# A change to a kernel

A Trainium2 kernel in raw Bass. Each change is traced through the code before it is run; then its result is given, and at the end why.

## The inputs

From the reference program:

~~~python
D_MODEL = 2048
BATCH = 1
SEQ = 256
DEPTH = 1
GRID_W = 64
CTX_LEN = 256
GLA_HEADS = 4
GLA_DK = 128
GLA_DV = 256
GLA_KEY_WIDTH = GLA_HEADS * GLA_DK
GLA_VAL_WIDTH = GLA_HEADS * GLA_DV
GATE_RANK = 16
GATE_TAU = 16.0
CHUNK = 64
FOURIER_GROUPS = 4
FOURIER_GROUP_DIM = 256
FOURIER_WIDTH = FOURIER_GROUPS * FOURIER_GROUP_DIM
N_BRANCHES = 2
D_FF = 4 * D_MODEL
N_MOD = 6
EPS = 1e-6
POS_TEMP = 10000.0
IN_SPLIT_WIDTHS = (GLA_KEY_WIDTH, GLA_KEY_WIDTH, GLA_VAL_WIDTH, GLA_VAL_WIDTH,
                   GATE_RANK, GATE_RANK, FOURIER_WIDTH, N_BRANCHES * D_MODEL)
IN_WIDTH = (2 * GLA_KEY_WIDTH + 2 * GLA_VAL_WIDTH + 2 * GATE_RANK
            + FOURIER_WIDTH + N_BRANCHES * D_MODEL)
HEAD_DIM = 128
D_MIX = D_MODEL
W_A = 6 * HEAD_DIM
W_B = 6 * HEAD_DIM
N_POOL_GROUPS = 4
POOL_WINDOWS = (2, 4, 8, 16)
G_C = HEAD_DIM
W_C = N_POOL_GROUPS * G_C
D_IN_TOT = 3 * W_A + 2 * W_B + W_C
K_SHORT = 3
K_CONFORMER = 31
K_FFN = 3
D_FF_2 = 5632
RMS_EPS = 1e-6
def setup_inputs(seed=0):
    out = dict(first_inputs(seed))
    for name, value in second_inputs(seed + 1).items():
        if name != "x":
            out[name + "_2"] = value
    return out
def setup_inputs(seed=0):
    import zlib
    import numpy as np
    out = dict(_drawn_inputs(seed))
    spreads = {}
    factors = {'ctx': 3.048,
     'c_ctx': 4.659,
     'norm1_g': 2.803,
     'b_lr_f': 7.175,
     'b_lr_b': 8.0,
     'gla_norm_g': 7.379,
     'conv_b_bias_2': 5.937,
     'ln_b_bias_2': 8.0,
     'conv_ffn_bias_2': 6.973,
     'norm2_g': 4.602}
    for name, (base, spread) in spreads.items():
        noise = np.random.default_rng([zlib.crc32(name.encode()), seed]).standard_normal(out[name].shape)
        drawn = base * np.exp(spread * noise) if base else spread * noise
        out[name] = __import__('jax').numpy.asarray(drawn.astype(out[name].dtype))
    for name, factor in factors.items():
        out[name] = (out[name] * factor).astype(out[name].dtype)
    return out
~~~

## The kernel

This version passes the check below. Parts that the changes do not touch are left out, as marked.

~~~python
import concourse.bass as bass
from concourse import mybir
from contextlib import ExitStack
P = 128
D = 2048
NT = 256
KT = D // P
GC = 512
NSLOT = 4
MODS = 6
HEADS, DK, DV = 4, 128, 256
KEYW, VALW, RANK = HEADS * DK, HEADS * DV, 16
# ... lines 13 to 29 left out
FT = FF2 // P
PROWS = [("c", KT), ("c_ctx", KT), ("b_mod", MODS * KT), ("norm1_g", KT), ("norm2_g", KT),
         ("final_norm_g", KT), ("norm_mix_pre_2", KT), ("norm_mix_post_2", KT), ("norm_ffn_pre_2", KT),
         ("norm_ffn_post_2", KT), ("gla_norm_g", DV // P), ("conv_a_w_2", 3 * TA),
# ... lines 34 to 37 left out
    COL[_name] = _n
    _n += _rows
NPARAM = _n
# ... lines 41 to 47 stand in the diff
    def inside(self, i, uses, frees):
        return Turns([a + i * uses for a in self.u], [a + i * b for a, b in zip(self.f, frees)])
    def passed(self, n, uses, frees):
        self.u = [a + n * uses for a in self.u]
        self.f = [a + n * b for a, b in zip(self.f, frees)]
def build(nc, ins, out):
# ... lines 54 to 57 left out
    with ctx:
# ... lines 59 to 72 left out
        hh = sb("hh", [P, KT, NT], f32r)
        hl = sb("hl", [P, KT, NT], f32r)
        tmp = sb("tmp", [P, 2, 4 * NT])
# ... lines 76 to 85 left out
        mpre = sb("mpre", [P, 2, 2, KT])
        mods = sb("mods", [P, 4 * KT])
        a2 = sb("a2", [P, KT])
        fixed = sb("fixed", [P, 4, 16])
        oss = sb("oss", [P, 2, 2 * HEADS])
        (stage_x, posT, ch, cl, lab, keb, tq, state, dft, mh, ml) = overlay(
            "region_a", 32768,
            [("stage_x", [P, 2, D], f32), ("posT", [P, KT, NT], f32)],
            [("ch", [P, KT, NT], f32r), ("cl", [P, KT, NT], f32r)],
            [("lab", [P, 2, KEYW], f32), ("keb", [P, 2, KEYW], f32), ("tq", [P, 2, KEYW], f32),
             ("state", [P, 2, HEADS, DV], f32), ("dft", [P, 2, 2 * NT], f32)],
            [("mh", [P, KT, NT], f32r), ("ml", [P, KT, NT], f32r)])
        (xT, kiT, qdT, sT, wlr, lrn, lrT, dec, con2, yfh, yfl, xT2) = overlay(
            "region_x", 16384,
            [("xT", [P, KT, NT], f32)],
# ... lines 101 to 104 left out
            [("xT2", [P, KT, NT], f32)])
        (stage_c, ctxT, csig, qn, kn, vn, un, ckn, cvn, oh, ol, sg, osb, pbuf, uT, cacc, yT, up1, up2, outn) = overlay(
            "region_b", 36864,
            [("stage_c", [P, 2, D], f32), ("ctxT", [P, KT, NT], f32),
             ("csig", [P, 2, KT], f32)],
# ... lines 110 to 114 left out
            [("yT", [P, KT, NT], f32), ("up1", [P, 4, NT], f32), ("up2", [P, 4, NT], f32)],
            [("outn", [P, 2, D], f32)])
        spill = nc.dram_tensor("spill", [P, KT * NT], f32, kind="Internal").ap()
# ... lines 118 to 125 left out
        tiles = lambda ap: ap.rearrange("p (t n) -> p t n", n=NT)
        pcol = lambda name, i=0, n=1: par[:, COL[name] + i:COL[name] + i + n]
        raw_full = [sem(f"raw_full{s}") for s in range(NSLOT)]
        hi_done = [sem(f"hi_done{s}") for s in range(NSLOT)]
        lo_done = [sem(f"lo_done{s}") for s in range(NSLOT)]
# ... lines 131 to 137 stand in the diff
            sg_a mt_ok mhi_ok mlo_ok x_back sg_v relu_ok rsq_ok hhi_ok hid_ok
            bsig_ok tap_ok a_ok mxh_ok mxl_ok pooled_ok pool_ps pool_sb pw_in ln_d ln_sq ln_ps ln_rt
            ln_z ln_sg vt_ok ct_ok cd_ok gs_ok gm_ok fhi_ok fid_ok gate_ok mrg_ok tap2_ok gu_ok out_ps out_sb stored""".split()
        S = {n: sem(n) for n in names}
# ... lines 142 to 152 left out
        def conv_hi(act, st, slots, width=GC, after3=False):
            for s, j, _ in pieces(slots):
                hi_piece(act, st, s, j, width, after3)
        def hi_piece(act, st, s, j, width=GC, after3=False):
# ... lines 157 to 160 left out
            if not (isinstance(st.u[o], int) and st.u[o] == 0):
                act.wait_ge(used[o], 2 * st.u[o] - 1 + j)
            if after3 and s == 1:
                act.wait_ge(used[s], 2 * st.u[s] - 1 + j)
            nc.scalar.activation(whi[:, r, :, 0:width], raw[:, s, 2 * j:2 * j + 2, 0:width],
                                 ACT.Copy).then_inc(hi_done[s], 1)
            if j == 1:
                st.u[s] = st.u[s] + 1
        def conv_lo(dve, st, slots, width=GC, behind=None):
            for s, j, _ in pieces(slots):
# ... lines 171 to 186 left out
        def group_done(eng, st, slots=4):
            eng.wait_ge(used[slots - 1], 2 * st.u[slots - 1])
        def mm_feature(pe, st, i, hi, lo, frees, slots=4, first=0, ntile=4, into=None, ready=None,
                       which=None, free=None):
            which = range(slots) if which is None else which
            if free:
                pe.wait_ge(*free)
            else:
                pe.wait_ge(acc_free[i], st.f[i])
            for n, s in enumerate(which):
                if ready:
                    ready(n)
                for j in range(2):
                    r = (2 * s + j) % 4
                    pe.wait_ge(lo_done[s], 2 * st.u[s] + j + 1)
                    for k in range(2):
                        kt = first + 4 * n + 2 * j + k
                        for t in range(ntile):
                            dst = acc[i][:, t * NT:(t + 1) * NT]
                            cols = slice(t * P, (t + 1) * P)
                            begin = kt == first and t % 2 == 0
                            nc.tensor.matmul(dst, whi[:, r, k, cols], hi[:, kt, :], start=begin, stop=False,
                                             skip_group_check=True)
                            nc.tensor.matmul(dst, whi[:, r, k, cols], lo[:, kt, :], start=False, stop=False,
                                             skip_group_check=True)
                            last = nc.tensor.matmul(dst, wlo[:, r, k, cols], hi[:, kt, :], start=False,
                                                    stop=kt == first + 4 * len(which) - 1,
                                                    skip_group_check=True)
                    last.then_inc(used[s], 1)
                st.u[s] = st.u[s] + 1
            st.f[i] = st.f[i] + frees
        def mod_piece(pe, st, i, s, j):
# ... lines 219 to 222 left out
            for k in range(2):
                kt = 4 * s + 2 * j + k
# ... lines 225 to 227 left out
            last.then_inc(used[s], 1)
# ... lines 229 to 232 left out
        def mod_turn(pe, n, i):
            pe.wait_ge(S["mrow_ok"], n + 1)
# ... lines 235 to 238 left out
        def mod_row(dve, st, i):
            group_done(dve, st)
            nc.vector.tensor_copy(mrow[:, :], acc[i][0:4, 0:GC]).then_inc(S["mrow_ok"], 1)
# ... lines 242 to 265 left out
        def mod_ticks_act(act, st, ticks, count):
            for _ in range(count):
                _, _, s, j = ticks.step()
# ... lines 269 to 277 left out
        def mm_token(pe, st, i, width, with_ctx, ready=None):
# ... lines 279 to 283 left out
            for s in range(4):
                if ready:
                    ready(s)
                for j in range(2):
                    r = (2 * s + j) % 4
                    pe.wait_ge(lo_done[s], 2 * st.u[s] + j + 1)
                    for k in range(2):
                        kt = 4 * s + 2 * j + k
# ... lines 292 to 299 left out
                    last.then_inc(used[s], 1)
# ... lines 301 to 319 left out
        def norm_squares(act, k, src):
            for q in range(4):
                n = 4 * k + q
                if n >= 2:
                    act.wait_ge(S["ms_ok"], n - 1)
                nc.scalar.activation(tiles(tmp[:, q % 2, :]), src[:, 4 * q:4 * q + 4, :], ACT.Square)\
                    .then_inc(S["sq_ok"], 1)
        def norm_sums(pe, k, bank):
            for q in range(4):
                pe.wait_ge(S["sq_ok"], 4 * k + q + 1)
                for t in range(4):
                    last = nc.tensor.matmul(bank[:, 0:NT], ones[:, :], tmp[:, q % 2, t * NT:(t + 1) * NT],
                                            start=q + t == 0, stop=q + t == 6)
                last.then_inc(S["ms_ok"], 1)
        def norm_root(act, k, bank, n=D, e=0):
            act.wait_ge(S["ms_ok"], 4 * k + 4)
            if k:
                act.wait_ge(S["rs_ok"], k)
            nc.scalar.activation(root[:, :], bank[:, 0:NT], ACT.Sqrt, bias=eps[:, e:e + 1],
                                 scale=1.0 / n).then_inc(S["rt_ok"], 1)
        def norm_rstd(dve, k):
            dve.wait_ge(S["rt_ok"], k + 1)
# ... lines 342 to 383 stand in the diff
            rows = tmp[:, 0, 0:NPB * P].rearrange("p (b n) -> p b n", b=NPB)
            for name, n in PROWS:
# ... lines 386 to 397 left out
            for c0, width, _ in TOKEN:
# ... lines 399 to 444 left out
        @block.gpsimd
        def _(pool):
# ... lines 447 to 460 stand in the diff
        @block.scalar
        def _(act):
# ... lines 463 to 472 left out
            nc.scalar.activation(csig[:, :, :], pcol("c", 0, 2 * KT).rearrange("p (v k) -> p v k", v=2),
                                 ACT.Sigmoid).then_inc(S["csig_ok"], 1)
            act.wait_ge(S["csil_ok"], 1)
            nc.scalar.activation(cv[:, :, 0:2], csil[:, :, :].rearrange("p v k -> p k v"), ACT.Copy)\
# ... lines 477 to 479 left out
            for q in range(4):
                act.wait_ge(S["xt_ps"], 5 + q)
                nc.scalar.activation(ctxT[:, 4 * q:4 * q + 4, :], tiles(mp[q % 2][:, :]), ACT.Copy)\
                    .then_inc(S["ct_sb"], 1)
            act.wait_ge(S["xt_sb"], 4)
            act.wait_ge(S["eps_ok"], 3)
            norm_squares(act, 0, xT)
            act.wait_ge(S["ct_sb"], 4)
            norm_squares(act, 1, ctxT)
            norm_root(act, 0, mp[0])
            norm_root(act, 1, mp[1])
            C = lambda *a, **k: conv_hi(act, *a, **k)
            with act.Fori(0, 3) as g:
                it = st.inside(g, 2, (0, 0))
                for b in range(2):
# ... lines 495 to 502 stand in the diff
                    group_done(act, st)
                    src = mp[n % 2][:, :].rearrange("p (t n) -> p t n", t=2)
                    if c0 == C_LR:
                        act.wait_ge(S["spill_ok"], 16)
# ... lines 507 to 509 left out
                        for t in range(2):
                            last = nc.scalar.activation(dst[:, t], src[:, t], ACT.Copy)
                    else:
                        dst = ckn[:, :, :] if c0 == C_K else cvn[:, :, c0 - C_V:c0 - C_V + GC]
                        last = nc.scalar.activation(dst, src, ACT.Copy)
# ... lines 515 to 519 left out
            for m, (src, d, t) in enumerate(SCANS):
# ... lines 521 to 527 left out
                nc.scalar.activation(tq[:, 0, :], tq[:, 0, :], ACT.Exp, scale=-1.0).then_inc(S["a_self"], 1)
# ... lines 529 to 543 left out
                if src:
                    act.wait_ge(S["qkT_ps"], l + 1)
                    nc.scalar.activation(kiT[:, :], mp[0][:, GC:2 * GC], ACT.Copy).then_inc(S["qkT_sb"], 1)
# ... lines 547 to 560 left out
            nc.scalar.activation(oss[:, 1, :], oss[:, 0, :], ACT.Sqrt, bias=eps[:, 0:1], scale=1.0 / DV)\
                .then_inc(S["ort_ok"], 1)
            for g in range(FGROUPS):
# ... lines 564 to 567 left out
                nc.scalar.activation(pbuf[:, :, 0:NT], pv[:, :, 0:NT], ACT.Copy)
                nc.scalar.activation(pbuf[:, :, NT:2 * NT], pv[:, :, NT:2 * NT], ACT.Copy, scale=-1.0)\
# ... lines 570 to 572 left out
                nc.scalar.activation(yfh[:, 2 * g:2 * g + 2, :], tiles(mp[1][:, 0:2 * NT]), ACT.Copy)\
                    .then_inc(S["yhi_ok"], 1)
                tick(T_FFT)
            for g in range(2):
                split_ahead(C, st)
                group_done(act, st)
                nc.scalar.activation(sg[:, 4 * g:4 * g + 4, :], tiles(acc[(7 + g) % 2][:, :]), ACT.Sigmoid)\
                    .then_inc(S["sg_a"], 1)
            for q in range(2):
                act.wait_ge(S["ot_ok"], q + 1)
                nc.scalar.activation(oh[:, 4 * q:4 * q + 4, :], tiles(tmp[:, q, :]), ACT.Copy)\
                    .then_inc(S["ohi_ok"], 1)
            act.wait_ge(S["olo_ok"], 2)
            with act.Fori(0, 4) as j:
                it = st.inside(j, 3, (0, 0))
                act.wait_ge(S["mlo_ok"], j + 1)
                for i in range(2):
                    split_ahead(C, it)
                    group_done(act, it)
# ... lines 592 to 598 stand in the diff
            with act.Fori(0, 4) as g:
                split_ahead(C, st.inside(g, 1, (0, 0)))
            st.passed(4, 1, (0, 0))
            all_read(act, F_OUT)
# ... lines 603 to 609 stand in the diff
                for g in range(4):
                    n = 4 * c + g
                    split_ahead(C, it)
                    group_done(act, it)
                    nc.scalar.activation(tmp[:, 0, :], acc[g % 2][:, :], ACT.Relu).then_inc(S["relu_ok"], 1)
                    act.wait_ge(S["rsq_ok"], n + 1)
                    nc.scalar.activation(mh[:, 4 * g:4 * g + 4, :], tiles(tmp[:, 1, :]), ACT.Copy)\
                        .then_inc(S["hhi_ok"], 1)
                for g in range(4):
                    split_ahead(C, it)
            st.passed(MLP_CHUNKS, 8, (0, 0))
            all_read(act, F_MLP)
            norm_squares(act, 3, xT2)
            norm_root(act, 3, mp[0])
# ... lines 624 to 630 stand in the diff
                    split_ahead(C, it)
            st.passed(2, 2, (0, 0))
            all_read(act, F_UB)
            nc.scalar.activation(uT[:, 24:30, :], uT[:, 24:30, :], ACT.Sigmoid).then_inc(S["bsig_ok"], 1)
            with act.Fori(0, 2) as g:
                it = st.inside(g, 2, (0, 0))
                for b in range(2):
                    split_ahead(C, it)
            st.passed(2, 2, (0, 0))
            split_ahead(C, st, width=C2_B - 4 * GC)
            tf = tmp[:, :, :].rearrange("p a n -> p (a n)")
            act.wait_ge(S["a_ok"], 1)
            nc.scalar.activation(mh[:, 0:TA, :], uT[:, 12:12 + TA, :], ACT.Copy).then_inc(S["mxh_ok"], 1)
            act.wait_ge(S["pool_ps"], 1)
            for t in range(TC):
                last = nc.scalar.activation(uT[:, 30 + t, :], mp[0][:, t * NT:(t + 1) * NT], ACT.Copy,
                                            scale=pcol("pool_scale_2", t))
            last.then_inc(S["pool_sb"], 1)
            act.wait_ge(S["pool_sb"], 1)
            nc.scalar.activation(mh[:, TA + TB:KT, :], uT[:, 30:34, :], ACT.Copy).then_inc(S["mxh_ok"], 1)
# ... lines 651 to 654 left out
            nc.scalar.activation(root[:, :], mp[1][:, GC:GC + NT], ACT.Sqrt, bias=eps[:, 1:2], scale=1.0 / WB)\
                .then_inc(S["ln_rt"], 1)
            act.wait_ge(S["ln_d"], 2)
            for t in range(TB):
                last = nc.scalar.activation(uT[:, 24 + t, :], uT[:, 24 + t, :], ACT.Identity,
                                            bias=pcol("ln_b_bias_2", t), scale=pcol("ln_b_gain_2", t))
# ... lines 661 to 665 left out
            nc.scalar.activation(mh[:, TA:TA + TB, :], uT[:, 24:30, :], ACT.Copy).then_inc(S["mxh_ok"], 1)
            with act.Fori(0, 4) as g:
                split_ahead(C, st.inside(g, 1, (0, 0)))
            st.passed(4, 1, (0, 0))
            all_read(act, F_OUT2)
            norm_squares(act, 5, yT)
            norm_root(act, 5, mp[0])
# ... lines 673 to 679 stand in the diff
                    split_ahead(C, it, **(kw if v else {}))
                    group_done(act, it)
                    up = (up1, up2)[v]
                    for t in range(4):
                        col = 16 * c + 4 * p + t + FT * v
                        last = nc.scalar.activation(
                            up[:, t, :], acc[v][:, t * NT:(t + 1) * NT], ACT.Identity,
                            bias=par[:, ds(COL["conv_ffn_bias_2"] + col, 1)],
                            scale=par[:, ds(COL["conv_ffn_w_2"] + 4 * FT + col, 1)])
                    last.then_inc(S["ct_ok"], 1)
                    act.wait_ge(S["cd_ok"], 2 * n + v + 1)
                    if v == 0:
                        nc.scalar.activation(tiles(tmp[:, 0, :]), up1[:, :, :], ACT.Sigmoid)\
                            .then_inc(S["gs_ok"], 1)
                    else:
                        act.wait_ge(S["gm_ok"], n + 1)
                        nc.scalar.activation(mh[:, 4 * p:4 * p + 4, :], tiles(tmp[:, 1, :]), ACT.Copy)\
                            .then_inc(S["fhi_ok"], 1)
            with act.Fori(0, 2) as c:
# ... lines 699 to 701 left out
                for g in range(4):
                    split_ahead(C, it)
# ... lines 704 to 706 left out
            for g in range(4):
                split_ahead(C, st, slots=3, last=g == 3, after3=True)
# ... lines 709 to 712 left out
        def _(dve):
            st = Turns()
            seen = [0]
            def own(ins):
# ... lines 717 to 724 stand in the diff
            conv_lo(dve, st, (0, 1))
            dve.wait_ge(S["par_ps"], 1)
# ... lines 727 to 729 left out
            nc.vector.tensor_tensor(csil[:, :, :], pcol("c", 0, 2 * KT).rearrange("p (v k) -> p v k", v=2),
# ... lines 731 to 735 left out
            C = lambda *a, **k: conv_lo(dve, *a, **k)
            def mod_evac(it, n, i):
                C(it, (2, 3))
                if not isinstance(n, int) or n:
                    mod_out(dve, n - 1, 1 - i)
                C(it, (0, 1))
# ... lines 742 to 745 left out
            for q in range(4):
                dve.wait_ge(S["xt_ps"], q + 1)
                nc.vector.tensor_tensor(xT[:, 4 * q:4 * q + 4, :], tiles(mp[q % 2][:, :]),
# ... lines 749 to 757 left out
            all_read(dve, (4, 4))
            for v in range(2):
# ... lines 760 to 767 stand in the diff
                split_ahead(C, st, width=width, nwidth=NEXT_W[n])
                group_done(dve, st)
# ... lines 770 to 785 left out
            dve.wait_ge(S["spill_ok"], 16)
# ... lines 787 to 789 left out
            for m, (src, d, t) in enumerate(SCANS):
# ... lines 791 to 843 left out
            for t in range(2):
                for h in range(HEADS):
                    n = t * HEADS + h
                    part = osb[:, t, h * DV:(h + 1) * DV]
                    last = nc.vector.tensor_scalar(part, part, oss[:, 0, n:n + 1], None, ALU.mult)
            last.then_inc(S["ons_ok"], 1)
            for g in range(FGROUPS):
                tick(T_FFT)
                dve.wait_ge(S["yhi_ok"], g + 1)
                nc.vector.tensor_tensor(yfl[:, 2 * g:2 * g + 2, :], tiles(mp[1][:, 0:2 * NT]),
# ... lines 854 to 858 left out
            for g in range(2):
                split_ahead(C, st)
                group_done(dve, st)
                i = (7 + g) % 2
                dve.wait_ge(S["sg_a"], g + 1)
                nc.vector.tensor_tensor(sg[:, 4 * g:4 * g + 4, :], tiles(acc[i][:, :]),
                                        sg[:, 4 * g:4 * g + 4, :], ALU.mult).then_inc(S["sg_v"], 1)
            dve.wait_ge(S["sg_v"], 2)
            for q in range(2):
                dve.wait_ge(S["oT_ps"], q + 1)
                for t in range(4):
                    i = 4 * q + t
                    last = nc.vector.scalar_tensor_tensor(
                        tmp[:, q, t * NT:(t + 1) * NT], mp[q][:, t * NT:(t + 1) * NT],
                        pcol("gla_norm_g", i % 2), sg[:, i, :], ALU.mult, ALU.mult)
                last.then_inc(S["ot_ok"], 1)
            for q in range(2):
                dve.wait_ge(S["ohi_ok"], q + 1)
                nc.vector.tensor_tensor(ol[:, 4 * q:4 * q + 4, :], tiles(tmp[:, q, :]),
                                        oh[:, 4 * q:4 * q + 4, :].bitcast(f32), ALU.subtract)\
                    .then_inc(S["olo_ok"], 1)
# ... lines 880 to 893 stand in the diff
                nc.vector.tensor_tensor(ml[:, ds(4 * j, 4), :], tiles(tmp[:, 0, :]),
                                        mh[:, ds(4 * j, 4), :].bitcast(f32), ALU.subtract)\
                    .then_inc(S["mlo_ok"], 1)
            st.passed(4, 3, (0, 0))
            def add_scaled(i, base, gate):
                for t in range(4):
                    x = xT2[:, ds(base + t, 1), :].rearrange("p a n -> p (a n)")
                    last = nc.vector.scalar_tensor_tensor(x, acc[i][:, t * NT:(t + 1) * NT],
                                                          mods[:, ds(gate + base + t, 1)], x,
# ... lines 903 to 905 left out
            with dve.Fori(0, 2) as g:
                it = st.inside(g, 2, (0, 0))
                for b in range(2):
                    split_ahead(C, it)
                    group_done(dve, it)
                    add_scaled(1 - b, 8 * g + 4 * b, 0).then_inc(acc_free[1 - b], 1)
            st.passed(2, 2, (0, 0))
# ... lines 913 to 919 stand in the diff
                    n = 4 * c + g
                    split_ahead(C, it)
                    group_done(dve, it)
                    dve.wait_ge(S["relu_ok"], n + 1)
                    nc.vector.scalar_tensor_tensor(tmp[:, 1, :], acc[g % 2][:, :], 0.0, tmp[:, 0, :],
                                                   ALU.max, ALU.mult).then_inc(S["rsq_ok"], 1)
                    dve.wait_ge(S["hhi_ok"], n + 1)
                    nc.vector.tensor_tensor(ml[:, 4 * g:4 * g + 4, :], tiles(tmp[:, 1, :]),
                                            mh[:, 4 * g:4 * g + 4, :].bitcast(f32), ALU.subtract)\
                        .then_inc(S["hid_ok"], 1)
                for g in range(4):
                    split_ahead(C, it)
                    group_done(dve, it)
                    add_scaled(g % 2, 4 * g, 3 * KT).then_inc(acc_free[g % 2], 1)
            st.passed(MLP_CHUNKS, 8, (0, 0))
            norm_rstd(dve, 3)
            dve.wait_ge(S["rs_ok"], 4)
            dve.wait_ge(S["ms_ok"], 16)
            for q in range(4):
                own(nc.vector.tensor_tensor(tiles(tmp[:, q % 2, :]), xT2[:, 4 * q:4 * q + 4, :], rbc(3),
                                            ALU.mult))
                for t in range(4):
                    last = nc.vector.tensor_scalar(xT2[:, 4 * q + t, :], tmp[:, q % 2, t * NT:(t + 1) * NT],
# ... lines 943 to 949 stand in the diff
                    split_ahead(C, it)
                    group_done(dve, it)
                    nc.vector.tensor_copy(uT[:, ds(3 * TA + 8 * g + 4 * b, 4), :], tiles(acc[b][:, :]))\
# ... lines 953 to 956 left out
            def tap(i, sh):
# ... lines 958 to 960 left out
                if sh == KCONV:
                    dve.wait_ge(S["tap_ok"], done + KCONV + 1)
                    ins = nc.vector.tensor_tensor(tile(24), cacc[:, 0, :], cacc[:, 1, :], ALU.add)
                else:
                    dve.wait_ge(S["tap_ok"], done + max(sh, 1))
                    w = par[:, ds(COL["conv_b_w_2"] + TB * (KCONV - 1 - sh) + i, 1)]
                    part = cacc[:, sh % 2, sh:NT]
                    if sh == 0:
                        ins = nc.vector.tensor_scalar(part, x, w, par[:, ds(COL["conv_b_bias_2"] + i, 1)],
                                                      ALU.mult, ALU.add)
                    elif sh == 1:
                        nc.vector.memset(cacc[:, 1, 0:1], 0.0)
                        ins = nc.vector.tensor_scalar(part, x[:, 0:NT - 1], w, None, ALU.mult)
                    else:
                        ins = nc.vector.scalar_tensor_tensor(part, x[:, 0:NT - sh], w, part, ALU.mult, ALU.add)
                ins.then_inc(S["tap_ok"], 1)
            def taps(g, n0):
                piece = [0]
                def add():
                    for n in range(n0 + 6 * piece[0], n0 + 6 * piece[0] + 6):
# ... lines 981 to 1015 left out
            for g in range(TC):
# ... lines 1017 to 1020 left out
                part = dst[:, g, :]
# ... lines 1022 to 1025 left out
            for g in range(TC):
                w = 2 << g
                part = (pa, pb)[g % 2][:, g, :]
# ... lines 1029 to 1045 left out
            nc.vector.tensor_tensor(uT[:, 24:30, :], uT[:, 24:30, :], rbc(1, TB), ALU.mult)\
                .then_inc(S["ln_d"], 1)
            dve.wait_ge(S["ln_sg"], 1)
            nc.vector.tensor_tensor(uT[:, 24:30, :], uT[:, 24:30, :],
                                    tmp[:, :, :].rearrange("p a n -> p (a n)")[:, 0:2 * WB]
# ... lines 1051 to 1054 left out
            with dve.Fori(0, 2) as g:
                it = st.inside(g, 2, (0, 0))
                for b in range(2):
                    split_ahead(C, it)
                    group_done(dve, it)
                    nc.vector.tensor_copy(yT[:, ds(8 * g + 4 * b, 4), :], tiles(acc[1 - b][:, :]))\
                        .then_inc(acc_free[1 - b], 1)
            st.passed(2, 2, (0, 0))
            def norm_add(k, name, sem_ok):
                norm_rstd(dve, k)
                dve.wait_ge(S["rs_ok"], k + 1)
                for q in range(4):
                    own(nc.vector.tensor_tensor(tiles(tmp[:, q % 2, :]), yT[:, 4 * q:4 * q + 4, :], rbc(k),
                                                ALU.mult))
                    for t in range(4):
                        x = xT2[:, 4 * q + t, :]
                        last = nc.vector.scalar_tensor_tensor(x, tmp[:, q % 2, t * NT:(t + 1) * NT],
                                                              pcol(name, 4 * q + t), x, ALU.mult, ALU.add)
                    last.then_inc(sem_ok, 1)
# ... lines 1074 to 1080 stand in the diff
                    group_done(dve, it)
                    up = (up1, up2)[v]
# ... lines 1083 to 1094 left out
                    if v == 0:
                        dve.wait_ge(S["gs_ok"], n + 1)
                        nc.vector.tensor_tensor(up1[:, :, :], up1[:, :, :], tiles(tmp[:, 0, :]), ALU.mult)\
                            .then_inc(S["gu_ok"], 1)
                    else:
                        dve.wait_ge(S["gu_ok"], n + 1)
                        dve.wait_ge(S["cd_ok"], 2 * n + 2)
                        nc.vector.tensor_tensor(tiles(tmp[:, 1, :]), up1[:, :, :], up2[:, :, :], ALU.mult)\
                            .then_inc(S["gm_ok"], 1)
                        dve.wait_ge(S["fhi_ok"], n + 1)
                        nc.vector.tensor_tensor(ml[:, 4 * p:4 * p + 4, :], tiles(tmp[:, 1, :]),
                                                mh[:, 4 * p:4 * p + 4, :].bitcast(f32), ALU.subtract)\
                            .then_inc(S["fid_ok"], 1)
            def down_add(g, n):
                y = yT[:, 4 * g:4 * g + 4, :]
                nc.vector.tensor_tensor(y, tiles(acc[g % 2][:, :]), y, ALU.add)\
# ... lines 1111 to 1134 left out
        def _(pe):
# ... lines 1136 to 1169 left out
            pe.wait_ge(S["eps_ok"], 3)
# ... lines 1171 to 1176 left out
                    mm_mod(it, 2 * g + 2 + b, b)
            st.passed(3, 2, (1, 1))
# ... lines 1179 to 1185 stand in the diff
            stc = 0
            ticks = Ticks()
            tick = lambda count: mod_ticks_pe(pe, st, ticks, count)
            for m, (src, d, t) in enumerate(SCANS):
# ... lines 1190 to 1215 left out
                if src:
                    pe.wait_ge(S["qk_ok"], l + 1)
                    for x in range(2):
                        for h in range(HEADS):
                            last = nc.tensor.transpose(mp[0][:, x * GC + h * P:x * GC + (h + 1) * P],
                                                       tmp[:, 1, x * GC + h * P:x * GC + (h + 1) * P], ident)
# ... lines 1222 to 1235 left out
                for ci in range(2):
# ... lines 1237 to 1251 left out
                                                    stop=True, skip_group_check=True)
                        stc += 1
# ... lines 1254 to 1259 stand in the diff
                else:
                    pe.wait_ge(S["o_ok"], 4)
# ... lines 1262 to 1271 left out
                for dt in range(2):
                    for part in range(2):
                        for t in range(2):
                            c0 = part * NT + dt * P
                            last = nc.tensor.matmul(mp[1][:, dt * NT:(dt + 1) * NT], dft[:, t, c0:c0 + P],
                                                    pbuf[:, t, part * NT:(part + 1) * NT],
                                                    start=part + t == 0, stop=part + t == 2)
# ... lines 1279 to 1281 left out
            for g in range(2):
                mm_feature(pe, st, (7 + g) % 2, hh, hl, 0)
# ... lines 1284 to 1292 left out
            pe.wait_ge(S["olo_ok"], 2)
            with pe.Fori(0, 4) as j:
# ... lines 1295 to 1305 stand in the diff
                it = st.inside(g, 2, (1, 1))
                for b in range(2):
                    mm_feature(pe, it, 1 - b, mh, ml, 1, ready=merged)
            st.passed(2, 2, (1, 1))
            norm_sums(pe, 2, mp[0])
# ... lines 1311 to 1317 stand in the diff
                               ready=(lambda s: pe.wait_ge(S["hid_ok"], 4 * c + s + 1)) if g == 0 else None)
            st.passed(MLP_CHUNKS, 8, (2, 2))
            norm_sums(pe, 3, mp[0])
            pe.wait_ge(S["rt_ok"], 4)
            norm_sums(pe, 4, mp[0])
# ... lines 1323 to 1329 stand in the diff
            for t in range(TB):
                last = nc.tensor.matmul(mp[1][:, 0:NT], ones[:, :], uT[:, 24 + t, :], start=t == 0,
# ... lines 1332 to 1335 left out
            pe.wait_ge(S["rt_ok"], 5)
# ... lines 1337 to 1341 left out
            for t in range(TB):
                last = nc.tensor.matmul(mp[1][:, GC:GC + NT], ones[:, :],
                                        tmp[:, t // 4, (t % 4) * NT:(t % 4 + 1) * NT], start=t == 0,
# ... lines 1345 to 1347 left out
            with pe.Fori(0, 2) as g:
                it = st.inside(g, 2, (1, 1))
                for b in range(2):
                    mm_feature(pe, it, 1 - b, mh, ml, 1)
            st.passed(2, 2, (1, 1))
            norm_sums(pe, 5, mp[0])
            pe.wait_ge(S["rt_ok"], 6)
            norm_sums(pe, 6, mp[0])
# ... lines 1356 to 1362 stand in the diff
                               free=(S["cd_ok"], 2 * (4 * c + pairs) - 1 + g) if g < 2 else None,
                               ready=(lambda s: pe.wait_ge(S["fid_ok"], 4 * c + s + 1)) if g == 0 else None)
# ... lines 1365 to 1369 left out
            for q in range(4):
# ... lines 1371 to 1373 left out
                elif q == 0:
                    pe.wait_ge(S["rt_ok"], 8)
                for t in range(2):
                    for f in range(4):
                        last = nc.tensor.transpose(mp[q % 2][:, t * GC + f * P:t * GC + (f + 1) * P],
                                                   xT2[:, 4 * q + f, t * P:(t + 1) * P], ident)
                last.then_inc(S["out_ps"], 1)
def constants():
# ... lines 1382 to 1389 left out
    con2 = np.zeros((P, 4 * P + 2), np.float32)
    for n, m in enumerate((s <= q, s >= q, s > q, s < q)):
# ... lines 1392 to 1430 left out
~~~

## The check

Each version is built for the chip and then run in the instruction-level simulator with its race detector on. The run must end, and the outputs must be finite and agree with the reference within bounds. A version can fail by a data race, a semaphore race, a deadlock, NaN or inf, wrong values, a read of memory that it has not written, or a refusal by the build. The simulator fills memory that was never written with NaN and refuses most reads of bytes that still belong to an earlier tile. The race detector takes semaphore waits and drains, with what follows from them, as order. Queue order serves between TensorE's matmuls and transposes, except in the row-tile case below; on another engine it does not order a compute instruction's write after an earlier compute instruction's read, whatever the distance. It also counts as data races, when nothing orders them, two engines on one PSUM bank and 32-partition quadrant, reads included; two matmuls from different row tiles of one tiling mode into one bank and quadrant; and two Pool instructions in which different Q7 cores both read or both write the same 16 partitions, the cores being counted from each operand's start partition. A wait on an engine's compute instruction covers its earlier compute instructions. Most reads of SBUF or PSUM bytes last written under another tensor's name are refused, padding included.

## Change 1, to the kernel above

~~~diff
--- before.py
+++ after.py
@@ -41,7 +41,6 @@
 NPB = -(-NPARAM // P)
 NPDMA = sum((COL[n] + r - 1) // P - COL[n] // P + 1 for n, r in PROWS)
 NCON = P + 4 * 16 + 2
-NORMS_BEFORE = [2, 2, 3, 5, 7]
 class Turns:
     def __init__(self, u=(0, 0, 0, 0), f=(0, 0)):
         self.u, self.f = list(u), list(f)
@@ -131,7 +130,7 @@
         used = [sem(f"used{s}") for s in range(NSLOT)]
         acc_free = [sem(f"acc_free{i}") for i in range(2)]
         names = """par_in con_in x_in ctx_in par_ps par_sb csig_ok csil_ok chi_ok cv_ok xt_ps xt_sb ct_sb
-            sq_ok ms_ok rt_ok rs_ok tm_ok t2_ok hi_ok lo_ok mod_a mod_b eps_ok spill_ok gla_in mrow_ok
+            sq_ok ms_ok rt_ok rs_ok tm_ok t2_ok hi_ok lo_ok mod_a mod_b eps_ok spill_ok gla_in dft_in mrow_ok
             mT_ps nat_v a_self v_self
             lrT_ps lrT_sb z_ps ln_ok la_ok cum_ps kexp_ok qexp_ok ke_ok qk_ok qkT_ps qkT_sb sc_ps sc_sb u_ps
             st_ok o_ok oss_ok ort_ok ons_ok oT_ps ot_ok ohi_ok olo_ok p_ps p_sb y_ps yhi_ok ylo_ok
@@ -342,42 +341,45 @@
             nc.vector.reciprocal(rstd[:, k % 2, :], root[:, :]).then_inc(S["rs_ok"], 1)
         def rbc(k, n=4):
             return rstd[:, k % 2:k % 2 + 1, :].to_broadcast([P, n, NT])
-        def apply_dve(dve, a, k, src, lo, hi):
-            def times(q):
-                n = 4 * a + q
-                if q == 0:
-                    dve.wait_ge(S["rs_ok"], k + 1)
-                    dve.wait_ge(S["ms_ok"], 4 * NORMS_BEFORE[a])
+        def apply_dve(dve, n0, norms, jobs):
+            def times(i):
+                n = n0 + i
+                src, k, hi, lo, q = jobs[i]
+                if i == 0:
+                    dve.wait_ge(S["rs_ok"], norms)
+                    dve.wait_ge(S["ms_ok"], 4 * norms)
                 if n >= 2:
                     dve.wait_ge(S["lo_ok"], n - 1)
-                nc.vector.tensor_tensor(tiles(tmp[:, q % 2, :]), src[:, 4 * q:4 * q + 4, :], rbc(k),
+                nc.vector.tensor_tensor(tiles(tmp[:, n % 2, :]), src[:, 4 * q:4 * q + 4, :], rbc(k),
                                         ALU.mult).then_inc(S["tm_ok"], 1)
-            def rest(q):
-                dve.wait_ge(S["hi_ok"], 4 * a + q + 1)
-                nc.vector.tensor_tensor(lo[:, 4 * q:4 * q + 4, :], tiles(tmp[:, q % 2, :]),
+            def rest(i):
+                n = n0 + i
+                src, k, hi, lo, q = jobs[i]
+                dve.wait_ge(S["hi_ok"], n + 1)
+                nc.vector.tensor_tensor(lo[:, 4 * q:4 * q + 4, :], tiles(tmp[:, n % 2, :]),
                                         hi[:, 4 * q:4 * q + 4, :].bitcast(f32),
                                         ALU.subtract).then_inc(S["lo_ok"], 1)
             times(0)
-            for q in range(4):
-                if q < 3:
-                    times(q + 1)
-                rest(q)
-        def apply_act(act, a, hi, scale, shift):
-            for q in range(4):
-                n = 4 * a + q
+            for i in range(len(jobs)):
+                if i + 1 < len(jobs):
+                    times(i + 1)
+                rest(i)
+        def apply_act(act, n0, jobs):
+            for i, (hi, scale, shift, q) in enumerate(jobs):
+                n = n0 + i
                 act.wait_ge(S["tm_ok"], n + 1)
                 for t in range(4):
                     kt = 4 * q + t
-                    part = tmp[:, q % 2, t * NT:(t + 1) * NT]
+                    part = tmp[:, n % 2, t * NT:(t + 1) * NT]
                     last = nc.scalar.activation(part, part, ACT.Identity,
                                                 bias=shift(kt) if shift else 0.0, scale=scale(kt))
                 last.then_inc(S["t2_ok"], 1)
                 act.wait_ge(S["t2_ok"], n + 1)
-                nc.scalar.activation(hi[:, 4 * q:4 * q + 4, :], tiles(tmp[:, q % 2, :]), ACT.Copy)\
+                nc.scalar.activation(hi[:, 4 * q:4 * q + 4, :], tiles(tmp[:, n % 2, :]), ACT.Copy)\
                     .then_inc(S["hi_ok"], 1)
-        def h_ready(pe, a, n=1):
+        def h_ready(pe, n0, per=1):
             def wait(s):
-                pe.wait_ge(S["lo_ok"], 4 * (a + n - 1) + s + 1)
+                pe.wait_ge(S["lo_ok"], n0 + per * (s + 1))
             return wait
         @block.sync
         def _(sp):
@@ -447,14 +449,14 @@
             pool.wait_ge(S["xt_sb"], 4)
             pool.dma_start(spill, xT[:, :, :].rearrange("p t n -> p (t n)")).then_inc(S["spill_ok"], 16)
             pool.wait_ge(S["spill_ok"], 16)
-            pool.wait_ge(S["lo_ok"], 4)
+            pool.wait_ge(S["lo_ok"], 7)
             for d, (w, b) in enumerate((("w_lr_f", "b_lr_f"), ("w_lr_b", "b_lr_b"))):
                 pool.dma_start(wlr[0:RANK, d, :], ins[w]).then_inc(S["gla_in"], 16)
                 pool.dma_start(wlr[RANK:RANK + 1, d, :], ins[b]).then_inc(S["gla_in"], 16)
             pool.dma_start(con2[:, :], ins["con2"]).then_inc(S["gla_in"], 16)
             pool.wait_ge(S["nat_v"], 4)
             pool.dma_start(dft[:, :, :], ins["dft"].rearrange("(t p) n -> p t n", p=P))\
-                .then_inc(S["gla_in"], 16)
+                .then_inc(S["dft_in"], 16)
             pool.wait_ge(S["mlo_ok"], 5)
             pool.dma_start(xT2[:, :, :].rearrange("p t n -> p (t n)"), spill).then_inc(S["x_back"], 16)
             pool.dma_start(pw[:, :, :], ins["pool_w_2"].rearrange("(g p) d -> p g d", p=P)).then_inc(S["pw_in"], 16)
@@ -495,8 +497,9 @@
                     split_ahead(C, it)
             st.passed(3, 2, (0, 0))
             act.wait_ge(S["mod_a"], 1)
-            apply_act(act, 0, hh, lambda kt: mpre[:, 0, 1, kt:kt + 1], lambda kt: mpre[:, 0, 0, kt:kt + 1])
-            apply_act(act, 1, ch, lambda kt: mpre[:, 1, 1, kt:kt + 1], lambda kt: mpre[:, 1, 0, kt:kt + 1])
+            first = [(hi, lambda kt, v=v: mpre[:, v, 1, kt:kt + 1], lambda kt, v=v: mpre[:, v, 0, kt:kt + 1])
+                     for v, hi in enumerate((hh, ch))]
+            apply_act(act, 0, [(*job, q) for q in range(4) for job in first])
             for n, (c0, width, cw) in enumerate(TOKEN):
                 split_ahead(C, st, width=width, nwidth=NEXT_W[n])
                 if cw:
@@ -592,7 +595,7 @@
                     nc.scalar.activation(tmp[:, i, :], acc[1 - i][:, :], ACT.Sigmoid)\
                         .then_inc(S["gate_ok"], 1)
                 split_ahead(C, it)
-                act.wait_ge(S["mt_ok"], j + 2)
+                act.wait_ge(S["mt_ok"], j + 1)
                 nc.scalar.activation(mh[:, ds(4 * j, 4), :], tiles(tmp[:, 0, :]), ACT.Copy)\
                     .then_inc(S["mhi_ok"], 1)
             st.passed(4, 3, (0, 0))
@@ -603,7 +606,8 @@
             norm_squares(act, 2, xT2)
             norm_root(act, 2, mp[0])
             act.wait_ge(S["mod_b"], 1)
-            apply_act(act, 2, hh, lambda kt: a2[:, kt:kt + 1], lambda kt: mods[:, KT + kt:KT + kt + 1])
+            apply_act(act, 8, [(hh, lambda kt: a2[:, kt:kt + 1], lambda kt: mods[:, KT + kt:KT + kt + 1], q)
+                               for q in range(4)])
             act.wait_ge(S["lo_ok"], 12)
             with act.Fori(0, MLP_CHUNKS) as c:
                 it = st.inside(c, 8, (0, 0))
@@ -624,7 +628,7 @@
             act.wait_ge(S["vt_ok"], 4)
             norm_squares(act, 4, xT2)
             norm_root(act, 4, mp[0])
-            apply_act(act, 3, hh, lambda kt: pcol("norm_mix_pre_2", kt), None)
+            apply_act(act, 12, [(hh, lambda kt: pcol("norm_mix_pre_2", kt), None, q) for q in range(4)])
             with act.Fori(0, 2) as g:
                 it = st.inside(g, 2, (0, 0))
                 for b in range(2):
@@ -673,7 +677,7 @@
             act.wait_ge(S["vt_ok"], 8)
             norm_squares(act, 6, xT2)
             norm_root(act, 6, mp[0])
-            apply_act(act, 4, hh, lambda kt: pcol("norm_ffn_pre_2", kt), None)
+            apply_act(act, 16, [(hh, lambda kt: pcol("norm_ffn_pre_2", kt), None, q) for q in range(4)])
             act.wait_ge(S["lo_ok"], 20)
             def ffn_pair(it, c, p, n, **kw):
                 for v in range(2):
@@ -717,8 +721,8 @@
                 ins.then_inc(S["v_self"], 1)
                 seen[0] += 1
                 dve.wait_ge(S["v_self"], seen[0])
-            for name in ("mt_ok", "mlo_ok", "tap_ok"):
-                dve.sem_inc(S[name], 1)
+            for name, n in (("mrg_ok", 2), ("mlo_ok", 1), ("tap_ok", 1)):
+                dve.sem_inc(S[name], n)
             nc.vector.memset(ones[:, :], 1.0).then_inc(S["eps_ok"], 1)
             nc.vector.memset(eps[:, 0:1], EPS).then_inc(S["eps_ok"], 1)
             nc.vector.memset(eps[:, 1:2], LN_EPS).then_inc(S["eps_ok"], 1)
@@ -760,8 +764,7 @@
                 last = nc.vector.scalar_tensor_tensor(mpre[:, v, 1, :], mpre[:, v, 1, :], 1.0,
                                                       pcol("norm1_g", 0, KT), ALU.add, ALU.mult)
             last.then_inc(S["mod_a"], 1)
-            apply_dve(dve, 0, 0, xT, hl, hh)
-            apply_dve(dve, 1, 1, ctxT, cl, ch)
+            apply_dve(dve, 0, 2, [job for q in range(4) for job in ((xT, 0, hh, hl, q), (ctxT, 1, ch, cl, q))])
             dve.wait_ge(S["spill_ok"], 16)
             nc.vector.memset(lrn[:, :, :, RANK:RANK + 1], 1.0)
             for n, (c0, width, cw) in enumerate(TOKEN):
@@ -880,14 +883,17 @@
             all_read(dve, F_MOD)
             with dve.Fori(0, 4) as j:
                 it = st.inside(j, 3, (0, 0))
-                for _ in range(3):
+                for _ in range(2):
                     split_ahead(C, it)
-                group_done(dve, it)
-                dve.wait_ge(S["gate_ok"], 2 * j + 2)
+                C(it, (2, 3))
                 for i in range(2):
+                    dve.wait_ge(used[2 * i + 1], 2 * it.u[2 * i + 1])
+                    dve.wait_ge(S["gate_ok"], 2 * j + 1 + i)
                     nc.vector.tensor_tensor(tmp[:, i, :], acc[1 - i][:, :], tmp[:, i, :], ALU.mult)\
                         .then_inc(S["mrg_ok"], 1)
-                dve.wait_ge(S["mrg_ok"], 2 * j + 2)
+                    if i == 0:
+                        C(it, (0, 1))
+                dve.wait_ge(S["mrg_ok"], 2 * j + 2 + 2)
                 nc.vector.tensor_tensor(tmp[:, 0, :], tmp[:, 0, :], tmp[:, 1, :], ALU.add)\
                     .then_inc(S["mt_ok"], 1)
                 dve.wait_ge(S["mhi_ok"], j + 1)
@@ -913,7 +919,7 @@
             nc.vector.scalar_tensor_tensor(a2[:, :], mods[:, 2 * KT:3 * KT], 1.0, pcol("norm2_g", 0, KT),
                                            ALU.add, ALU.mult).then_inc(S["mod_b"], 1)
             norm_rstd(dve, 2)
-            apply_dve(dve, 2, 2, xT2, hl, hh)
+            apply_dve(dve, 8, 3, [(xT2, 2, hh, hl, q) for q in range(4)])
             with dve.Fori(0, MLP_CHUNKS) as c:
                 it = st.inside(c, 8, (0, 0))
                 for g in range(4):
@@ -943,7 +949,7 @@
                                                    pcol("final_norm_g", 4 * q + t), None, ALU.mult)
                 last.then_inc(S["vt_ok"], 1)
             norm_rstd(dve, 4)
-            apply_dve(dve, 3, 4, xT2, hl, hh)
+            apply_dve(dve, 12, 5, [(xT2, 4, hh, hl, q) for q in range(4)])
             with dve.Fori(0, 2) as g:
                 it = st.inside(g, 2, (0, 0))
                 for b in range(2):
@@ -1074,7 +1080,7 @@
             norm_add(5, "norm_mix_post_2", S["vt_ok"])
             own(nc.vector.memset(yT[:, :, :], 0.0))
             norm_rstd(dve, 6)
-            apply_dve(dve, 4, 6, xT2, hl, hh)
+            apply_dve(dve, 16, 7, [(xT2, 6, hh, hl, q) for q in range(4)])
             def ffn_pair(it, c, p, n):
                 for v in range(2):
                     split_ahead(C, it)
@@ -1179,7 +1185,7 @@
             mod_turn(pe, 7, 1)
             for n, (c0, width, cw) in enumerate(TOKEN):
                 mm_token(pe, st, n % 2, width, cw, ready=h_ready(pe, 0, 2) if n == 0 else None)
-            pe.wait_ge(S["gla_in"], 96)
+            pe.wait_ge(S["gla_in"], 80)
             pe.wait_ge(S["nat_v"], 4)
             pe.wait_ge(acc_free[1], st.f[1])
             pe.wait_ge(acc_free[0], st.f[0])
@@ -1254,6 +1260,7 @@
                     last.then_inc(S["u_ps"], 1)
                     tick(T_STATE)
             tick(T_ONORM)
+            pe.wait_ge(S["dft_in"], 16)
             for g in range(FGROUPS):
                 if g:
                     pe.wait_ge(S["p_sb"], g)
@@ -1295,11 +1302,11 @@
                 it = st.inside(j, 3, (0, 0))
                 for i in range(2):
                     pe.wait_ge(S["sg_v"], 2)
-                    mm_feature(pe, it, 1 - i, hh, hl, 0, free=(S["mt_ok"], j + 1))
+                    mm_feature(pe, it, 1 - i, hh, hl, 0, free=(S["mrg_ok"], 2 * j + 1 + i))
                 mm_feature(pe, it, 1, yfh, yfl, 0, which=(0, 1), free=(S["gate_ok"], 2 * j + 1))
                 mm_feature(pe, it, 0, oh, ol, 0, which=(2, 3), free=(S["gate_ok"], 2 * j + 2))
             st.passed(4, 3, (0, 0))
-            pe.wait_ge(S["mt_ok"], 5)
+            pe.wait_ge(S["mrg_ok"], 2 + 8)
             def merged(s):
                 pe.wait_ge(S["mlo_ok"], s + 2)
             with pe.Fori(0, 2) as g:
@@ -1311,7 +1318,7 @@
             with pe.Fori(0, MLP_CHUNKS) as c:
                 it = st.inside(c, 8, (2, 2))
                 for g in range(4):
-                    mm_feature(pe, it, g % 2, hh, hl, 0, ready=h_ready(pe, 2),
+                    mm_feature(pe, it, g % 2, hh, hl, 0, ready=h_ready(pe, 8),
                                free=(S["rsq_ok"], 4 * c + g - 1) if g >= 2 else None)
                 for g in range(4):
                     mm_feature(pe, it, g % 2, mh, ml, 1, free=(S["rsq_ok"], 4 * c + g + 3) if g < 2 else None,
@@ -1323,7 +1330,7 @@
             with pe.Fori(0, 4) as g:
                 it = st.inside(g, 2, (1, 1))
                 for b in range(2):
-                    mm_feature(pe, it, b, hh, hl, 1, ready=h_ready(pe, 3))
+                    mm_feature(pe, it, b, hh, hl, 1, ready=h_ready(pe, 12))
             st.passed(4, 2, (1, 1))
             mm_feature(pe, st, 0, hh, hl, 1, ntile=2)
             pe.wait_ge(S["tap_ok"], (KCONV + 1) * TB + 1)
@@ -1356,7 +1363,7 @@
             def ffn(it, c, pairs, slots):
                 for p in range(pairs):
                     for v in range(2):
-                        mm_feature(pe, it, v, hh, hl, 0, ready=h_ready(pe, 4),
+                        mm_feature(pe, it, v, hh, hl, 0, ready=h_ready(pe, 16),
                                    free=(S["cd_ok"], 2 * (4 * c + p) - 1 + v) if p else None)
                 for g in range(4):
                     mm_feature(pe, it, g % 2, mh, ml, 1, slots=slots,
~~~

### Trace

1. Hunks in order.
 - `NORMS_BEFORE` is removed.
 - Semaphore `dft_in` is added.
 - `apply_dve` and `apply_act` now take a running index `n0` and a job list, and `h_ready` takes `n0`; they touch `tmp[:, n % 2]`, `tm_ok`, `t2_ok`, `hi_ok`, `lo_ok`.
 - Pool waits `lo_ok` 7 in place of 4, and the `dft` load signals `dft_in`.
 - ACT and DVE interleave the hh and ch jobs.
 - In the merge loop ACT waits `mt_ok` j+1. The start increments become `mrg_ok` 2, `mlo_ok` 1, `tap_ok` 1. DVE splits its third conversion and multiplies `acc[1]` earlier. PE frees accumulators on `mrg_ok`.
 - Later norms use n0 = 8, 12, 16.
 - PE waits `gla_in` 80, and `dft_in` 16 before the Fourier groups.

2. Job order. DVE builds (xT,hh,q0), (ctxT,ch,q0), (xT,hh,q1) and so on to n=7. ACT builds `[(*job, q) for q in range(4) for job in first]`, which is hh q0, ch q0, hh q1, the same order. The lambdas bind `v=v`, so hh takes `mpre[:, 0]` and ch takes `mpre[:, 1]`, as before. `rbc(k)` uses k=0 for xT and k=1 for ctxT. These are separate halves of `rstd`, so both can be live together.

3. Can the first multiply start too early, or never? `times(0)` waits `rs_ok` 2 and `ms_ok` 8. The old first call waited `rs_ok` 1 and `ms_ok` 8, and the second, adjacent call waited `rs_ok` 2. Both roots were therefore already issued ahead of this place. `ms_ok` 8 says PE has read every square out of `tmp`.

4. Slot trips on `tmp`.
 - n=0 and n=1 go to halves 0 and 1 with no `lo_ok` wait.
 - The DVE order is times(0), times(1), rest(0), times(2), rest(1).
 - times(2) waits `lo_ok` 1, set by rest(0), which precedes it on the queue. rest(0) itself waited `hi_ok` 1, so ACT's read of half 0 is over too.
 - times(7) waits `lo_ok` 6, which is rest(5), the last reader of half 1. The last trip issues only rest(7).
 - ACT at n waits `tm_ok` n+1, scales in place, waits its own `t2_ok` n+1, then copies.
 
 Every reuse rests on a semaphore rather than on queue order.

5. What was under ch and cl? They share region_a with `stage_x` and `posT`, and ch is now written at n=1. The transposes of `stage_x` came before `xt_ps`, which the xT additions waited for. The DVE reads of `posT` feed `xt_sb`; ACT waits `xt_sb` 4 before the squares, and DVE then waits `rs_ok` 2, which follows from those squares. Writing cl in rest(1) is thus ordered after DVE's own reads of `posT`.

6. Does `lo_ok` 7 release xT for the `wlr` and `con2` loads? The last xT job is index 6. times(6) precedes rest(6), and rest(6) is the seventh increment; a wait on an engine's compute instruction covers its earlier compute instructions. The spill was already waited for, and ACT's squares lie behind `rs_ok`. The old 4 would have been too small here; 7 is exact. The later `lrn` memset by DVE, also over xT, follows rest(6)'s wait on `hi_ok` 7, which needs `tm_ok` 7, the read itself.

7. PE's first token group waits `lo_ok` ≥ 2(s+1): 2, 4, 6, 8. At s=0 both hh q0 and ch q0 are complete with their low parts; at s=3 all eight are. ctxT's bytes in region_b are rewritten by evacuations behind `group_done`, so after `lo_ok` 8. Later calls:
 - n0=8 gives 9..12, with norms 3 (`ms_ok` 12).
 - n0=12 gives 13..16, with norms 5.
 - n0=16 gives 17..20, with norms 7.
 
 These match the old thresholds and the explicit waits on 12 and 20.

8. The `gla_in` count is two `wlr` weights, two biases and `con2`: five DMAs, 80. PE waits the full total, so no partial count can satisfy it; the Trainium skill's page "DMA: Bandwidth & Descriptors" makes the full sum the only proof of landing. `dft_in` receives one DMA, 16, in a semaphore of its own. The printed `dft` reads are PE matmuls after the new wait. Pool still waits `nat_v` 4 before overwriting the cl bytes, and PE waits `nat_v` independently, so no cycle appears. `lab`, `keb`, `tq` and `state` sit beside `dft` in the same layout, so a late load does not strike them. Whether an omitted line waits on `gla_in` above 80 is not visible.

9. Merge loop, PE frees. `mrg_ok` starts at 2.
 - j=0: `acc[1]` needs 1 and `acc[0]` needs 2; both hold, and `sg_v` 2 covers the preceding readers.
 - j=1: `acc[1]` needs 3, the multiply i=0 of j=0; `acc[0]` needs 4, the multiply i=1.
 - j=3: 7 and 8, the multiplies of j=2.
 - After the loop: 10, all eight multiplies.
 
 The third group still waits on `gate_ok`, so sigmoid reads are over before PE overwrites each accumulator.

10. DVE slot counts. `split_ahead`'s body is left out; `mod_evac` shows the pattern (2,3) then (0,1), with slots 0 and 1 one use ahead. With U uses entering j, DVE holds u0,u1=U+1 and u2,u3=U. After two `split_ahead` calls these are U+3 and U+2; `C(it, (2, 3))` makes the latter U+3. For i=0 the wait is `used[1]` ≥ 2(U+3), the end of PE's third use of slot 1, which closes the `yfh` sum in `acc[1]`. Then `C(it, (0, 1))` makes u0,u1=U+4, and i=1 waits `used[3]` ≥ 2(U+3), the end of the `oh` sum in `acc[0]`. Three uses per slot match `st.passed(4, 3, ...)`.

11. Can the inserted `C(it, (0, 1))` deadlock? It reuses buffers of slots 2 and 3, hence needs PE's `oh` group. That needs `gate_ok` 2j+2, which ACT raises before its third `split_ahead`, and the low parts of slots 2 and 3, which DVE has just made. ACT's high parts for slots 0 and 1 come before its `mt_ok` wait. Nothing there depends on the later multiply, so the chain moves.

12. Bank and `tmp` hazards. DVE reads `acc[1]` while PE writes `acc[0]`: separate two-bank tensors. ACT's sigmoid on each is finished by `gate_ok` 2j+1+i. The sum waits `mrg_ok` 2j+4, both multiplies of this trip. It then raises `mt_ok` to j+1, ACT's exact new threshold with no initial credit. The next sigmoid into `tmp` waits `mlo_ok` j+1 in its own trip, after the subtraction and the sum. Pool's `mlo_ok` 5 still means four trips plus the credit, so `yfh` is fully read before `xT2` returns.

13. `sem_inc` by 2 happens once, on DVE, before any other `mrg_ok` increment, also on DVE. A single engine supplies all of them, so no foreign increment can meet PE's wait.

14. Weighing: no printed line yields a fault. The riskiest new access is PE's early overwrite of `acc[1]` for j+1, closed by `free=(S["mrg_ok"], 2 * j + 1 + i)`. Residual doubt lies in omitted waits on `gla_in` and in `split_ahead`'s hidden body. The forecast is that the version passes.

Verdict before the run: it passes the check (chance of passing: 86 in 100).

### Result

The version passed the check.

## Why change 1 passed

A near version failed with a data race:

~~~text
RaceCondition: Single-core race (core 0)
READ(xT) without proper synchronization with prior op WRITE(con2) that updates gla_in to 80, but this READ only waited on gla_in >= 0. The prior op is SDMA packets on SWDGE queue 0 (qPoolDynamic) engines 0,1,2,3,4,5,6,7,8,9,10,11,12,13,14,15 (#5 on engine 0).
Prior Instruction I-1128 :  PL DMACopy out=[dt.float32@con2_set:[[514, 128], [1, 514]]] in=[dt.float32@in_con2_set:[[514, 128], [1, 514]]] queue=qPoolDynamic mode=Copy oob_is_err=True cce_op=AluOpType.bypass single_packet=False ant_dge_precooked=False  update:S[gla_in]+=16
[cut]
~~~

From that version to this one:

~~~diff
--- before.py
+++ after.py
@@ -450,5 +450,5 @@
             pool.dma_start(spill, xT[:, :, :].rearrange("p t n -> p (t n)")).then_inc(S["spill_ok"], 16)
             pool.wait_ge(S["spill_ok"], 16)
-            pool.wait_ge(S["lo_ok"], 4)
+            pool.wait_ge(S["lo_ok"], 7)
             for d, (w, b) in enumerate((("w_lr_f", "b_lr_f"), ("w_lr_b", "b_lr_b"))):
                 pool.dma_start(wlr[0:RANK, d, :], ins[w]).then_inc(S["gla_in"], 16)
~~~

The place most easily broken is Pool's overwrite of xT. `wlr` and `con2` share `region_x` with xT, and Pool loads them once its wait passes. In the kernel before the change the four xT jobs came first, so `lo_ok` 4 meant that xT was finished.

The change interleaves the jobs: xT stands at indices 0, 2, 4 and 6, ctxT at 1, 3, 5 and 7. DVE issues `times(6)` after `rest(4)` and before `rest(5)`. `lo_ok` 4 comes from `rest(3)`, when only the reads at 0, 2 and 4 lie behind it. `pool.wait_ge(S["lo_ok"], 7)` waits for `rest(6)`, which comes after `times(6)`, the last of these reads of xT.

The near version differs only in keeping 4. Its message names a READ(xT) that "only waited on gla_in >= 0" against the WRITE(con2) that takes `gla_in` to 80. The reader's id is not in the printed part; it is likely `times(6)`.

The deciding rule is the check's: off TensorE, only waits and drains, with what follows from them, order engine accesses, and a wait on an engine's compute instruction covers its earlier compute instructions. The code supplies the counts. On a chip the early load could replace xT before it is read (not run).

The trace in hindsight. Step 6 decided it: it finds the last xT read at index 6, ties it to the seventh `lo_ok` increment, and says "The old 4 would have been too small here", which the near version's race bears out. Its "7 is exact" goes too far: `times(6)` is issued before `rest(5)`, so `lo_ok` 6 would already cover the last xT read, and 7 is enough with one to spare. 

Steps 10 and 11 rested on the left-out body of `split_ahead`, and step 12 on the left-out declaration of the accumulators. Step 8 left open whether an omitted line waits on `gla_in` above 80; now five DMAs reach only 80, so a reached wait above that would hang, and the pass settles that doubt for the simulator. Step 14 named the early overwrite of `acc[1]` as riskiest; the shown fault lay at step 6's place.

To carry over. When two job lists that share a completion counter are interleaved, recount every wait on that counter, above all one that lets a DMA overwrite a source: the threshold must cover the last read of that source in the new order.
